# A change to a kernel

A Trainium2 kernel in Tile for eight cores. Each change is traced through the code before it is run; then its result is given, and at the end why.

## The inputs

From the reference program:

~~~python
D_MODEL = 1024
BATCH = 1
SEQ = 512
DEPTH = 2
DEC_BATCH = 1
DEC_SEQ = 512
PAST_LEN = 128
HEAD_DIM = 128
N_MEM = 256
MEM_HEADS = 4
MEM_WIDTH = MEM_HEADS * HEAD_DIM
DIL_GROUPS = ((128, 1), (512, 4), (2048, 16))
DIL_HEADS = 8
DIL_WIDTH = DIL_HEADS * HEAD_DIM
GLA_HEADS = 4
GLA_DK = D_MODEL // 2 // GLA_HEADS
GLA_DV = D_MODEL // GLA_HEADS
GLA_KW = GLA_HEADS * GLA_DK
GLA_VW = GLA_HEADS * GLA_DV
GLA_RANK = 16
GLA_TAU = 16.0
GLA_CHUNK = 64
BRANCH_A = DIL_WIDTH + MEM_WIDTH
BRANCH_B = GLA_VW + MEM_WIDTH
IN_A = 3 * len(DIL_GROUPS) * DIL_WIDTH + MEM_WIDTH + BRANCH_A
IN_B = 2 * GLA_KW + GLA_VW + 2 * GLA_RANK + MEM_WIDTH + BRANCH_B
N_A = (DEPTH + 1) // 2
N_B = DEPTH // 2
EPS = 1e-6
NEG = -1e30
kernel_name = 'hybrid_dilated_gla_memory_encoder'
F32 = jnp.float32
_drawn_inputs = setup_float32
def setup_float32(seed: int = 0) -> dict:
    key = jax.random.key(0)
    ks = jax.random.split(key, 24)
    def w(k, shape, fan_in):
        return jax.random.normal(k, shape, F32) * (fan_in ** -0.5)
    def gain(k, shape):
        return 1.0 + 0.02 * jax.random.normal(k, shape, F32)
    return {
        'x_prompt': jax.random.normal(ks[0], (BATCH, SEQ, D_MODEL), F32),
        'x_sample': jax.random.normal(ks[1], (DEC_BATCH, DEC_SEQ, D_MODEL), F32),
        'mem_prompt': jax.random.normal(ks[2], (BATCH, N_MEM, D_MODEL), F32),
        'mem_sample': jax.random.normal(ks[3], (DEC_BATCH, N_MEM, D_MODEL), F32),
        'a_ln': gain(ks[4], (N_A, D_MODEL)),
        'a_win': w(ks[5], (N_A, D_MODEL, IN_A), D_MODEL),
        'a_mln': gain(ks[6], (N_A, D_MODEL)),
        'a_wmem': w(ks[7], (N_A, D_MODEL, 2 * MEM_WIDTH), D_MODEL),
        'a_wout': w(ks[8], (N_A, BRANCH_A, D_MODEL), BRANCH_A),
        'b_ln': gain(ks[9], (N_B, D_MODEL)),
        'b_win': w(ks[10], (N_B, D_MODEL, IN_B), D_MODEL),
        'b_wg_f': w(ks[11], (N_B, GLA_RANK, GLA_KW), GLA_RANK),
        'b_bg_f': 0.1 * jax.random.normal(ks[12], (N_B, GLA_KW), F32),
        'b_wg_b': w(ks[13], (N_B, GLA_RANK, GLA_KW), GLA_RANK),
        'b_bg_b': 0.1 * jax.random.normal(ks[14], (N_B, GLA_KW), F32),
        'b_onorm': gain(ks[15], (N_B, GLA_DV)),
        'b_mln': gain(ks[16], (N_B, D_MODEL)),
        'b_wmem': w(ks[17], (N_B, D_MODEL, 2 * MEM_WIDTH), D_MODEL),
        'b_wout': w(ks[18], (N_B, BRANCH_B, D_MODEL), BRANCH_B),
        'lnf': gain(ks[19], (D_MODEL,)),
    }
def setup_float32(seed=0):
    import zlib
    import numpy as np
    out = dict(_drawn_inputs(seed))
    spreads = {}
    factors = {'a_ln': 8.0,
     'a_mln': 8.0,
     'b_ln': 3.149,
     'b_bg_f': 4.2,
     'b_bg_b': 11.96,
     'b_onorm': 55.752,
     'b_mln': 23.995,
     'lnf': 8.049}
    for name, (base, spread) in spreads.items():
        noise = np.random.default_rng([zlib.crc32(name.encode()), seed]).standard_normal(out[name].shape)
        drawn = base * np.exp(spread * noise) if base else spread * noise
        out[name] = __import__('jax').numpy.asarray(drawn.astype(out[name].dtype))
    for name, factor in factors.items():
        out[name] = (out[name] * factor).astype(out[name].dtype)
    return out
def setup_inputs():
    return {k: jnp.asarray(v).astype(jnp.bfloat16) for k, v in setup_float32(0).items()}
~~~

## The kernel

This version passes the check below. Parts that the changes do not touch are left out, as marked.

~~~python
import numpy as np
from concourse import bass, mybir
from concourse.libnrt import (
    PhysicalAddress,
    get_dma_mask_from_physical,
    logical_to_physical_core_id,
)
AF = mybir.ActivationFunctionType
OP = mybir.AluOpType
AX = mybir.AxisListType
ET = mybir.EngineType
F32 = mybir.dt.float32
F16 = mybir.dt.float16
BF16 = mybir.dt.bfloat16
D = 1024
EPS = 1e-6
INVS = 128.0 ** -0.5
# ... lines 18 to 30 left out
    dist = np.concatenate([d1, d23], 2).reshape(128, 3072).astype(np.float32)
# ... lines 32 to 46 left out
    free = get_dma_mask_from_physical(ps, pd) & ~taken
# ... lines 48 to 58 left out
def _group_send(tc, cc, sem, src_of, dst):
    for arm in tc.SwitchCoreId([ET.Pool], n=256):
        me, phys = _phys(arm)
        g0 = me - me % 4
        taken, tr = 0, []
        for j in range(4):
            m = _engines(phys[me], phys[g0 + j], taken, 4)
            taken |= m
            tr.append(_transfer(phys[g0 + j], m, sem.sem, src_of(j), dst(me % 4)))
        cc.remote_dma_fused(tr)
def kernel(tc, ins, outs):
    nc = tc.nc
    V, S, P, T = nc.vector, nc.scalar, nc.gpsimd, nc.tensor
# ... lines 72 to 80 left out
    with ExitStack() as st:
        cp = st.enter_context(tc.sbuf_pool(name="const", bufs=1))
        wp = st.enter_context(tc.sbuf_pool(name="work", bufs=2))
        r1 = st.enter_context(tc.sbuf_pool(name="r1", bufs=1, reuse_waits="tile"))
        r2 = st.enter_context(tc.sbuf_pool(name="r2", bufs=1))
        K = 1024
        p_z = st.enter_context(tc.psum_pool(name="pz", bufs=2))
        p_s = st.enter_context(tc.psum_pool(name="ps", bufs=2))
        p_t = st.enter_context(tc.psum_pool(name="pt", bufs=1))
        p_o = st.enter_context(tc.psum_pool(name="po", bufs=1))
        def zp():
            return p_z.tile([128, 512], F32, name="zp")
        def zp16():
            return p_z.tile([128, 8, 128], F16, name="zp")
        id32 = cp.tile([128, 128], F32, name="id32")
        nc.scalar.dma_start(out=id32[:], in_=id32_d[:, :])
        gsb = cp.tile([128, 4, 8], BF16, name="gsb")
        gain = lambda n: ins[n][0].rearrange("(p k) -> p k", k=8)
# ... lines 99 to 106 stand in the diff
        mt = cp.tile([128, 2, D], BF16, name="mt", tag="mt")
        xres = cp.tile([128, D], BF16, name="xres")
        for arm in tc.SwitchCoreId([ET.SP], n=256):
            me, _ = _phys(arm)
            xs = ins["x_prompt" if me < 4 else "x_sample"][0]
            xv = xs.rearrange("(u r) d -> u r d", r=4)
            for r in range(4):
                nc.sync.dma_start(out=xt[:, r, :], in_=xv[:, r, :])
        gf = cp.tile([128, 4, 8], F32, name="gf")
        V.tensor_copy(gf[:, 0, :], gsb[:, 0, :])
        id16 = cp.tile([128, 128], F16, name="id16")
        V.tensor_copy(id16[:], id32[:])
        idb = cp.tile([128, 128], BF16, name="idb")
        V.tensor_copy(idb[:], id32[:])
# ... lines 121 to 124 left out
        wv = cp.tile([128, 8, 3, 256], BF16, name="wv", tag="wv")
        wqk = cp.tile([128, 6, 8, 256], BF16, name="wqk", tag="wqk")
        wg = cp.tile([128, 8, 256], BF16, name="wg", tag="wg")
        wqm = cp.tile([128, 8, 128], BF16, name="wqm", tag="wqm")
        wgm = cp.tile([128, 8, 128], BF16, name="wgm")
        def ld(out, in_):
            nc.sync.dma_start(out=out, in_=in_)
# ... lines 132 to 139 left out
        dist = cp.tile([128, 4, 768], BF16, name="dist", tag="dist")
        wblr = cp.tile([128, 8, 32], BF16, name="wblr")
        wbvg = cp.tile([128, 8, 512], BF16, name="wbvg")
        wbm = cp.tile([128, 8, 2, 128], BF16, name="wbm")
        wgate = cp.tile([32, 2, 128], BF16, name="wgate")
        P.memset(wgate[:], 0.0)
        bgb = cp.tile([128, 2], BF16, name="bgb")
        onb = cp.tile([128, 256], BF16, name="onb")
        lnfb = cp.tile([128, D], BF16, name="lnfb")
        mk = cp.tile([128, 2, 128], F32, name="mk")
        with tc.manual_schedule(engines={ET.SP}):
# ... lines 151 to 191 left out
            wbq = cp.tile([128, 8, 2, 128], BF16, name="wbq", tag="mt")
            for c in range(2):
                ld(wbq[:, :, c, :], bwin[:, :, bass.ds(rr * 128 + 512 * c, 128)])
        V.tensor_copy(gf[:, 1:4, :], gsb[:, 1:4, :])
        bgf = cp.tile([128, 2], F32, name="bgf")
        V.tensor_copy(bgf[:], bgb[:])
        flip = [0]
        def evac(out, in_, scale=None, eng=None):
            flip[0] ^= 1
            if (flip[0] if eng is None else eng == "v"):
                if scale is None:
                    V.tensor_copy(out, in_)
                else:
                    V.tensor_scalar(out, in_, scale, None, OP.mult)
            else:
                if scale is None:
                    S.copy(out, in_)
                else:
                    S.activation(out, in_, AF.Copy, scale=scale)
# ... lines 211 to 221 stand in the diff
                S.activation(sq_junk[:], x[:, i, :], AF.Square, scale=1.0 / 32,
                             accum_out=ss[:])
            else:
# ... lines 225 to 231 stand in the diff
        def gain_mul(out, ps, gi, k0, k1):
            V.tensor_tensor(
                out, ps, gf[:, gi, k0:k1].unsqueeze(2).to_broadcast([128, k1 - k0, 128]),
                OP.mult)
# ... lines 236 to 267 stand in the diff
            for k in range(8):
                T.transpose(ps[:, k, :], t[:, :, k], id16[:])
            o = slice(128 * i, 128 * i + 128)
# ... lines 271 to 276 stand in the diff
                T.matmul(ps[0:n_out, :], w_of_k(k), rhs_of_k(k), start=k == 0, stop=k == 7)
            return ps
        vA = cp.tile([128, 4, 3, 256], F16, name="vA", tag="vA")
        def proj_v(r):
            for a, b in ((0, 2), (2, 3)):
                n = (b - a) * 256
                ps = zp()
                for k in range(8):
                    T.matmul(
                        ps[:, 0:n], hT[:, k, 128 * r : 128 * r + 128],
                        wv[:, k, a:b, :], start=k == 0, stop=k == 7,
                    )
                evac(vA[:, r, a:b, :], ps[:, 0:n].rearrange("p (g c) -> p g c", c=256), eng="s")
        ybA = cp.tile([128, 4, 2, 128], BF16, name="ybA", tag="ybA")
        ybH = cp.tile([128, 4, 128], BF16, name="ybH", tag="ybH")
# ... lines 292 to 300 left out
        def silu_gate(w_of_k, rhs, nm):
            ps = projT(w_of_k, 128, rhs)
            th = wp.tile([128, 512], F32, name="th")
            S.activation(th[:], ps[:], AF.Tanh, scale=0.5)
            sg = cp.tile([128, 512], F32, name=nm, tag=nm)
            V.scalar_tensor_tensor(sg[:], th[:], 1.0, ps[:], OP.add, OP.mult)
            return sg
        hTk = lambda k: hT[:, k, :]
        prs = {}
        def d1(hh, r):
            sl = slice(128 * r, 128 * r + 128)
            sc = p_s.tile([128, 1024], F32, name="sc")
# ... lines 313 to 320 left out
            nm = wp.tile([128, 1], F32, name="nm", bufs=4)
            V.tensor_reduce(nm[:], sb[:], AX.X, OP.max, negate=True)
            pr = wp.tile([128, 768], F16, name="pr")
            L = wp.tile([128, 1], F32, name="L", bufs=4)
# ... lines 325 to 332 left out
            pt = p_t.tile([128, 1024], F16, name="pt")
# ... lines 334 to 342 left out
            ov = p_o.tile([128, 512], F32, name="ov")
# ... lines 344 to 369 left out
        def m1(qT, kT):
            sc = p_s.tile([128, 1024], F32, name="sc")
            for i in range(4):
                T.matmul(sc[:, 256 * i : 256 * i + 256], qT[:, 128 * i : 128 * i + 128],
                         kT[:], start=True, stop=True)
            nm = wp.tile([128, 4], F32, name="nmm")
            V.tensor_reduce(nm[:], sc[:].rearrange("p (i m) -> p i m", i=4), AX.X, OP.max,
                            negate=True)
            pr = wp.tile([128, 4, 256], F16, name="prm", bufs=1)
            L = wp.tile([128, 4], F32, name="Lm")
            for i in range(4):
                S.activation(pr[:, i, :], sc[:, 256 * i : 256 * i + 256], AF.Exp,
                             bias=nm[:, i : i + 1], accum_out=L[:, i : i + 1])
            rl = wp.tile([128, 4], F32, name="rlm")
            V.reciprocal(rl[:], L[:])
            for i in range(4):
                V.tensor_scalar(pr[:, i, :], pr[:, i, :], rl[:, i : i + 1], 0.5, OP.mult,
                                OP.mult)
            return pr
        def m2(pr):
            pt = p_t.tile([128, 1024], F16, name="pt")
            for i in range(4):
                for t in range(2):
                    T.transpose(pt[:, 128 * (4 * t + i) : 128 * (4 * t + i) + 128],
                                pr[:, i, 128 * t : 128 * t + 128], id16[:])
            pts = wp.tile([128, 1024], F16, name="ptsm", bufs=1)
            evac(pts[:], pt[:], eng="s")
            return pts
        def m3(pts, vm, emit):
            ov = p_o.tile([128, 512], F32, name="ov")
            for t in range(2):
                T.matmul(ov[:], vm[:, t, :], pts[:, 512 * t : 512 * t + 512], start=t == 0,
                         stop=t == 1)
            emit(ov)
        def send(src_of, out, slot, nm):
            with tc.collective(replica_groups=CHIP, shared_outs=[out[:]], sems=1,
                               stream=nm) as cc:
                _group_send(tc, cc, cc.sems[0], src_of, slot)
                cc.wait_inc(cc.sems[0], 16, acquire=[out[:]])
        def emit_a(ov):
            for r in range(4):
                V.tensor_tensor(
                    ybA[:, :, 1, r::4],
                    ov[:, 128 * r : 128 * r + 128].rearrange("p (j x) -> p j x", j=4),
                    sgm[:, 128 * r : 128 * r + 128].rearrange("p (j x) -> p j x", j=4),
                    OP.mult,
                )
# ... lines 417 to 423 stand in the diff
                proj_qk(0, i)
            sg[0] = silu_gate(lambda k: wg[:, k, 0:128], hTk, "sg0")
            h0 = lambda r: d3(0, r, sg[0], ybA[:, :, 0, :])
            proj_v(0)
            d1(0, 0)
            proj_v(1)
            d1(0, 1)
            proj_v(2)
            d2(0, 0)
            proj_v(3)
# ... lines 434 to 453 left out
            ps = projT(lambda k: wqm[:, k, :], 128, hTk)
            qmA = cp.tile([128, 512], F16, name="qmA")
            evac(qmA[:], ps[:], INVS)
            d1(1, 1)
            kT_a, vm_a = mem_kv(0, wmem["a_wmem"])
            d2(1, 0)
            sg[1] = silu_gate(lambda k: wg[:, k, 128:256], hTk, "sg1")
            h1 = lambda r: d3(1, r, sg[1], ybH)
# ... lines 462 to 713 stand in the diff
            for arm in tc.SwitchCoreId([ET.Pool], n=256):
                me, phys = _phys(arm)
                near = phys[me] // 4 == phys[0] // 4
                m = _engines(phys[me], phys[0], 0, 16 if near else 8)
                if me == 0:
                    cc.wait_entry_barrier(synchronizes=[fin[:]])
                for h in range(2):
                    hs = slice(512 * h, 512 * h + 512)
                    if me:
                        cc.remote_dma_fused([_transfer(phys[0], m, sem[me // 4][h].sem,
                                                       ob[:, hs], fin[:, me, hs])])
                        continue
                    for g, (a, b) in enumerate(((1, 4), (4, 8))):
# ... lines 727 to 730 left out
        for arm in tc.SwitchCoreId([ET.SP], n=256):
            me, _ = _phys(arm)
            if me == 0:
                nc.sync.dma_start(out=outs[0][0, 0:128, :], in_=ob[:])
                for h in range(2):
                    hs = slice(512 * h, 512 * h + 512)
# ... lines 737 to 741 left out
~~~

## The check

Each version is built for the chip and then run in the instruction-level simulator with its race detector on. The run must end, and the outputs must be finite and agree with the reference within bounds. A version can fail by a data race, a semaphore race, a deadlock, NaN or inf, wrong values, a read of memory that it has not written, or a refusal by the build. The simulator fills memory that was never written with NaN and refuses most reads of bytes that still belong to an earlier tile. Tile gives a tile its slot at its first write; tiles of one tag take their slots in the order in which the code first writes them, while other ready work may be reordered; a deadlock over slots is found when the kernel is built.

## Change 1, to the kernel above

~~~diff
--- before.py
+++ after.py
@@ -99,8 +99,8 @@
         nc.scalar.dma_start(out=gsb[:, 0, :], in_=gain("a_ln"))
         wz = cp.tile([128, 512], BF16, name="wz")
         V.memset(wz[:], 0.0)
-        S.activation(wz[:, 0:1], wz[:, 0:1], AF.Exp)
-        V.memset(wz[:, 0:1], 0.0)
+        wa = cp.tile([128, 1], F32, name="wa")
+        S.activation(wa[:], wz[:, 0:1], AF.Exp)
         pid = nc.sync.partition_id()
         rr = nc.sync.snap(pid % 4)
         xt = r1.tile([128, 4, D], BF16, name="xt", offset=0)
@@ -211,11 +211,11 @@
         nhalf = cp.tile([128, 4], F32, name="nhalf")
         V.memset(nhalf[:], -0.5)
         sq_junk = cp.tile([128, D], BF16, name="sqj")
-        sq_junk2 = cp.tile([128, D], BF16, name="sqj2")
+        sq_junk2 = cp.tile([128, D], BF16, name="sqj2", tag="h2s")
         def rstd_of(rs, ms):
             V.tensor_scalar(rs, ms, EPS, None, OP.add)
             P.tensor_tensor(rs, rs, nhalf[:, 0 : rs.shape[1]], OP.pow)
-        def normed(x, i, nm, off, eng):
+        def normed(x, i, nm, tag, eng):
             ss = cp.tile([128, 1], F32, name=f"ss{nm}{i}")
             rs = cp.tile([128, 1], F32, name=f"rs{nm}{i}")
             if eng == "s":
@@ -225,7 +225,7 @@
                 V.scalar_tensor_tensor(sq_junk2[:], x[:, i, :], 1.0 / 1024, x[:, i, :],
                                        OP.mult, OP.mult, accum_out=ss[:])
             rstd_of(rs[:], ss[:])
-            t = r1.tile([128, 128, 8], F16, name=f"xh{nm}{i}", offset=off)
+            t = cp.tile([128, 128, 8], F16, name=f"xh{nm}{i}", tag=tag)
             V.tensor_scalar(t[:], x[:, i, :].rearrange("t (p k) -> t p k", k=8), rs[:],
                             None, OP.mult)
             return t
@@ -236,32 +236,54 @@
         hT = r2.tile([128, 8, 512], F16, name="hT", offset=0)
         def x_T():
             wps = zp()
-            for i in range(14):
+            for i in range(11):
                 T.matmul(wps[:], wz[:, 0:128], wz[:], start=True, stop=True)
-            xh = [normed(xt, r, "x", (8 + 2 * r) * K, "v" if r == 2 else "s") for r in range(4)]
-            for r in range(4):
+            ss = [cp.tile([128, 1], F32, name=f"ssx{r}") for r in range(4)]
+            rs = [cp.tile([128, 1], F32, name=f"rsx{r}") for r in range(4)]
+            xh = [r1.tile([128, 128, 8], F16, name=f"xhx{r}", offset=(8 + 2 * r) * K)
+                  for r in range(4)]
+            ps = {}
+            def rstd(r):
+                rstd_of(rs[r][:], ss[r][:])
+            def scale(r):
+                V.tensor_scalar(xh[r][:], xt[:, r, :].rearrange("t (p k) -> t p k", k=8),
+                                rs[r][:], None, OP.mult)
+            def tr(r):
+                ps[r] = (zp16(), p_t.tile([128, 8, 128], F16, name="pt"))
+                for k in range(8):
+                    T.transpose(ps[r][k > 4][:, k, :], xh[r][:, :, k], id16[:])
+            def out(r):
                 o = slice(128 * r, 128 * r + 128)
-                if r in (0, 2):
-                    ps = zp16()
-                    for k in range(8):
-                        T.transpose(ps[:, k, :], xh[r][:, :, k], id16[:])
-                    gain_mul(hT[:, :, o], ps[:], 0, 0, 8)
-                    continue
-                kk = 0 if r == 1 else 5
-                if kk:
-                    ps = p_t.tile([128, 8, 128], F16, name="pt")
-                    for k in range(kk):
-                        T.transpose(ps[:, k, :], xh[r][:, :, k], id16[:])
-                    gain_mul(hT[:, 0:kk, o], ps[:, 0:kk, :], 0, 0, kk)
-                ps = zp16()
-                for k in range(kk, 8):
-                    T.transpose(ps[:, k, :], xh[r][:, :, k], id16[:])
-                for k in range(kk, 8):
-                    S.activation(hT[:, k, o], ps[:, k, :], AF.Copy, scale=gf[:, 0, k : k + 1])
+                gain_mul(hT[:, 0:5, o], ps[r][0][:, 0:5, :], 0, 0, 5)
+                for k in range(5, 8):
+                    S.activation(hT[:, k, o], ps[r][1][:, k, :], AF.Copy,
+                                 scale=gf[:, 0, k : k + 1])
+            with tc.manual_schedule(engines={ET.DVE, ET.Activation, ET.Pool}):
+                for r in range(3):
+                    S.activation(sq_junk[:], xt[:, r, :], AF.Square, scale=1.0 / 32,
+                                 accum_out=ss[r][:])
+                rstd(0)
+                scale(0)
+                tr(0)
+                V.scalar_tensor_tensor(sq_junk2[:], xt[:, 3, :], 1.0 / 1024, xt[:, 3, :],
+                                       OP.mult, OP.mult, accum_out=ss[3][:])
+                rstd(1)
+                rstd(3)
+                scale(1)
+                tr(1)
+                out(0)
+                rstd(2)
+                scale(3)
+                out(1)
+                scale(2)
+                tr(3)
+                out(3)
+                tr(2)
+                out(2)
         hmT = [r2.tile([128, 8, 256], F16, name=f"hmT{i}", offset=(8 + 4 * i) * K) for i in range(2)]
         mh = {}
         def mem_norm(i):
-            mh[i] = normed(mt, i, "m", (16 + 2 * i) * K, "s")
+            mh[i] = normed(mt, i, "m", ("yrA", "yrG")[i], "s")
         def mem_T(i):
             t = mh[i]
             ps = zp16()
@@ -271,6 +293,10 @@
             gain_mul(hmT[0][:, :, o], ps[:], 1, 0, 8)
             for k in range(8):
                 S.activation(hmT[1][:, k, o], ps[:, k, :], AF.Copy, scale=gf[:, 3, k : k + 1])
+        grow = cp.tile([128, D], BF16, name="grow")
+        ld(grow[:], ins["b_ln"][0:1, :].to_broadcast([128, D]))
+        woa = r1.tile([128, 12, D], BF16, name="woa", offset=0)
+        ld(woa[:], ins["a_wout"][0].rearrange("(b p) n -> p b n", p=128))
         def projT(w_of_k, n_out, rhs_of_k):
             ps = zp()
             for k in range(8):
@@ -417,7 +443,6 @@
         yrA = cp.tile([128, 4, 2, 128], BF16, name="yrA", tag="yrA")
         yrH = cp.tile([128, 4, 128], BF16, name="yrH", tag="yrH")
         sg = [None, None]
-        woa = r1.tile([128, 12, D], BF16, name="woa", offset=0)
         with tc.manual_schedule(engines={ET.PE}):
             x_T()
             for i in range(6):
@@ -462,252 +487,274 @@
             h1(0)
             d2(1, 1)
             prm = m1(qmA, kT_a)
-            ld(woa[:], ins["a_wout"][0].rearrange("(b p) n -> p b n", p=128))
             sgm = silu_gate(lambda k: wgm[:, k, :], hTk, "sgm")
             h1(1)
             d1(1, 2)
             ptm = m2(prm)
             d1(1, 3)
             m3(ptm, vm_a, emit_a)
+            send(lambda j: ybA[:, j, :, :], yrA, lambda m: yrA[:, m, :, :], "ya")
             kT_b, vm_b = mem_kv(1, wmem["b_wmem"])
             d2(1, 2)
             h1(2)
             d2(1, 3)
             h1(3)
-        send(lambda j: ybA[:, j, :, :], yrA, lambda m: yrA[:, m, :, :], "ya")
-        send(lambda j: ybH[:, j, :], yrH, lambda m: yrH[:, m, :], "yh")
-        wob = cp.tile([128, 12, D], BF16, name="wob", tag="wqk")
-        ld(wob[:], ins["b_wout"][0].rearrange("(b p) n -> p b n", p=128))
-        def out_proj(res_id, res, blocks, wo, nm):
-            xo = p_s.tile([128, 1024], F32, name="sc")
-            early, late = blocks
+            send(lambda j: ybH[:, j, :], yrH, lambda m: yrH[:, m, :], "yh")
+            wob = cp.tile([128, 12, D], BF16, name="wob", tag="wqk")
+            ld(wob[:], ins["b_wout"][0].rearrange("(b p) n -> p b n", p=128))
             hs = [slice(0, 512), slice(512, 1024)]
-            for h in hs:
-                T.matmul(xo[:, h], res_id, res[:, h], start=True, stop=False)
-                for l, row in early:
-                    T.matmul(xo[:, h], l, wo[:, row, h], start=False, stop=False)
-            ss = cp.tile([128, 2], F32, name=f"sso{nm}")
-            for i, h in enumerate(hs):
-                for n, (l, row) in enumerate(late):
-                    T.matmul(xo[:, h], l, wo[:, row, h], start=False, stop=n == len(late) - 1)
-                S.activation(sq_junk[:, h], xo[:, h], AF.Square, scale=1.0 / 32,
-                             accum_out=ss[:, i : i + 1])
-            rs = cp.tile([128, 1], F32, name=f"rso{nm}")
-            V.tensor_scalar(rs[:], ss[:, 0:1], ss[:, 1:2], EPS, OP.add, OP.add)
-            return xo, rs, P.tensor_tensor(rs[:], rs[:], nhalf[:, 0:1], OP.pow)
-        xo, rs2, rs2_i = out_proj(
-            idb[:], xres,
-            ([(yrA[:, s, 0, :], 2 * s) for s in range(4)]
-             + [(yrA[:, s, 1, :], 8 + s) for s in range(4)],
-             [(yrH[:, s, :], 2 * s + 1) for s in range(4)]),
-            woa, "a")
-        kt = r1.tile([128, 2, 4, 4, 128], BF16, name="kt", offset=0)
-        i0 = P.memset(kt[:], 0.0)
-        tc.add_manual_dep(
-            i0.ins, rs2_i.ins.name,
-            mybir.DependencyInfo(mybir.DependencyClass.NoSync, mybir.DependencyReason.DATA),
-            reason="the norm goes first on Pool")
-        xh2 = cp.tile([128, 128, 8], F16, name="xh2", tag="dist")
-        i1 = V.tensor_scalar(xh2[:, 0:64, :],
-                             xo[:, 0:512].rearrange("t (p k) -> t p k", k=8), rs2[:], None,
-                             OP.mult)
-        i2 = S.activation(xh2[:, 64:128, :],
-                          xo[:, 512:1024].rearrange("t (p k) -> t p k", k=8), AF.Copy,
-                          scale=rs2[:])
-        tc.declare_no_dep(i2.ins, i1.ins, reason="they read different PSUM banks")
-        h2s = cp.tile([128, 8, 128], F16, name="h2s", tag="h2s")
-        psa, psb = zp16(), zp16()
-        for k in range(8):
-            T.transpose((psa if k < 5 else psb)[:, k, :], xh2[:, :, k], id16[:])
-        gain_mul(h2s[:, 0:5, :], psa[:, 0:5, :], 2, 0, 5)
-        for k in range(5, 8):
-            S.activation(h2s[:, k, :], psb[:, k, :], AF.Copy, scale=gf[:, 2, k : k + 1])
-        h2T = cp.tile([128, 4, 8, 128], F16, name="h2T", tag="wv")
-        send(lambda j: h2s[:], h2T, lambda m: h2T[:, m, :, :], "h")
-        x2 = cp.tile([128, D], F32, name="x2", tag="wg")
-        V.tensor_copy(x2[:, 0:512], xo[:, 0:512])
-        S.copy(x2[:, 512:1024], xo[:, 512:1024])
-        h2k = lambda k: h2T[:, :, k, :]
-        ps = projT(lambda k: wblr[:, k, :], 32, h2k)
-        lrT = cp.tile([32, 512], F16, name="lrT", tag="qk04")
-        V.tensor_copy(lrT[:], ps[0:32, :])
-        ab = r1.tile([128, 2, 512], F32, name="ab", offset=8 * K)
-        mn = r1.tile([128, 2, 512], F32, name="mn", offset=12 * K)
-        for d in range(2):
-            ps = zp()
-            T.matmul(ps[:], wgate[:, d, :], lrT[:], start=True, stop=True)
-            S.activation(ab[:, d, :], ps[:], AF.Abs, bias=bgf[:, d : d + 1])
-            V.tensor_scalar(mn[:, d, :], ps[:], bgf[:, d : d + 1], 0.0, OP.add, OP.min)
-        S.activation(ab[:], ab[:], AF.Exp, scale=-1.0)
-        S.activation(ab[:], ab[:], AF.Ln, bias=1.0)
-        Pf = cp.tile([128, 512], F32, name="Pf")
-        Pb = cp.tile([128, 544], F32, name="Pb")
-        P.memset(Pb[:, 0:1], 0.0)
-        V.tensor_tensor_scan(Pf[:], mn[:, 0, :], ab[:, 0, :], 0.0, OP.add, OP.subtract)
-        V.tensor_tensor_scan(Pb[:, 1:513], mn[:, 1, :], ab[:, 1, :], 0.0, OP.add, OP.subtract)
-        qB = cp.tile([128, 512], BF16, name="qB", tag="qk00")
-        kB = cp.tile([128, 512], BF16, name="kB", tag="qk01")
-        ps = projT(lambda k: wbq[:, k, 0, :], 128, h2k)
-        evac(qB[:], ps[:], INVS, eng="s")
-        ps = projT(lambda k: wbq[:, k, 1, :], 128, h2k)
-        evac(kB[:], ps[:], eng="s")
-        ex = r1.tile([128, 2, 512], F32, name="ex", offset=20 * K)
-        s32 = lambda ap: ap.rearrange("p (s i) -> p s i", i=32)
-        rhof = Pf[:, 15:512:32]
-        rhob = Pb[:, 16:512:32]
-        V.tensor_tensor(s32(ex[:, 0, :]), s32(Pf[:]),
-                        rhof.unsqueeze(2).to_broadcast([128, 16, 32]), OP.subtract)
-        V.tensor_tensor(s32(ex[:, 1, :]), rhob.unsqueeze(2).to_broadcast([128, 16, 32]),
-                        s32(Pb[:, 0:512]), OP.subtract)
-        tab = cp.tile([128, 180], F32, name="tab")
-        v4 = lambda ap: ap.rearrange("p (c s) -> p c s", s=4)
-        rf, rb = v4(rhof), v4(rhob)
-        q4 = lambda ap: ap.unsqueeze(3).to_broadcast([128, 4, 4, 4])
-        k4 = lambda ap: ap.unsqueeze(2).to_broadcast([128, 4, 4, 4])
-        F4 = lambda d: tab[:, 64 * d : 64 * d + 64].rearrange("p (c a s) -> p c a s", a=4, s=4)
-        G = lambda i: v4(tab[:, 128 + 12 * i : 140 + 12 * i])
-        V.tensor_tensor(F4(0), q4(rf), k4(rf), OP.subtract)
-        V.tensor_tensor(F4(1), k4(rb), q4(rb), OP.subtract)
-        b3 = lambda ap: ap.unsqueeze(2).to_broadcast([128, 3, 4])
-        endf = Pf[:, 127:384:128]
-        begb = Pb[:, 128:512:128]
-        V.tensor_tensor(G(0), rf[:, 1:4, :], b3(endf), OP.subtract)
-        V.tensor_tensor(G(1), b3(endf), rf[:, 0:3, :], OP.subtract)
-        V.tensor_tensor(G(2), b3(begb), rb[:, 0:3, :], OP.subtract)
-        V.tensor_tensor(G(3), rb[:, 1:4, :], b3(begb), OP.subtract)
-        dcy = tab[:, 176:180]
-        V.tensor_tensor(dcy[:, 0:2], Pf[:, 255:384:128], Pf[:, 127:256:128], OP.subtract)
-        V.tensor_tensor(dcy[:, 2:4], Pb[:, 256:512:128], Pb[:, 128:384:128], OP.subtract)
-        eq = cp.tile([128, 2, 512], BF16, name="eq", tag="sg0")
-        ek = cp.tile([128, 2, 512], F32, name="ek", tag="dist")
-        qt = cp.tile([128, 2, 512], BF16, name="qt", tag="sg1")
-        k0 = cp.tile([128, 2, 512], F32, name="k0", tag="vA")
-        for d in range(2):
-            S.activation(ek[:, d, :], ex[:, d, :], AF.Exp, scale=-1.0 / 16)
-            S.activation(eq[:, d, :], ex[:, d, :], AF.Exp, scale=1.0 / 16)
-        S.activation(tab[:], tab[:], AF.Exp, scale=1.0 / 16)
-        for d in range(2):
-            V.tensor_tensor(k0[:, d, :], ek[:, d, :], kB[:], OP.mult)
-        V.tensor_tensor(qt[:], eq[:], qB[:].unsqueeze(1).to_broadcast([128, 2, 512]), OP.mult)
-        qin = cp.tile([128, 2, 384], BF16, name="qin")
-        kin = cp.tile([128, 2, 384], BF16, name="kin")
-        s12 = lambda i: tab[:, 128 + 12 * i : 140 + 12 * i].unsqueeze(2).to_broadcast([128, 12, 32])
-        V.tensor_tensor(s32(kin[:, 0, :]), s32(k0[:, 0, 0:384]), s12(1), OP.mult)
-        V.tensor_tensor(s32(kin[:, 1, :]), s32(k0[:, 1, 128:512]), s12(3), OP.mult)
-        V.tensor_tensor(s32(qin[:, 0, :]), s32(qt[:, 0, 128:512]), s12(0), OP.mult)
-        V.tensor_tensor(s32(qin[:, 1, :]), s32(qt[:, 1, 0:384]), s12(2), OP.mult)
-        k0v = k0[:].rearrange("p d (c s i) -> p d c s i", s=4, i=32)
-        for a in range(4):
+            def nodep(later, first):
+                for x in later:
+                    tc.declare_no_dep(x.ins, first.ins, reason="they use different PSUM banks")
+            def out_res(res_id, res):
+                xo = p_s.tile([128, 1024], F32, name="sc")
+                for h in hs:
+                    T.matmul(xo[:, h], res_id, res[:, h], start=True, stop=False)
+                return xo
+            def out_early(xo, blocks, wo):
+                for h in hs:
+                    for l, row in blocks:
+                        T.matmul(xo[:, h], l, wo[:, row, h], start=False, stop=False)
+            def out_late(xo, blocks, wo, grow, xg, nm):
+                ss = cp.tile([128, 2], F32, name=f"sso{nm}")
+                mm = [[T.matmul(xo[:, h], l, wo[:, row, h], start=False, stop=n == len(blocks) - 1)
+                       for n, (l, row) in enumerate(blocks)] for h in hs]
+                sq = [S.activation(sq_junk[:, h], xo[:, h], AF.Square, scale=1.0 / 32,
+                                   accum_out=ss[:, i : i + 1]) for i, h in enumerate(hs)]
+                gm = [V.tensor_tensor(xg[:, h], xo[:, h], grow[:, h], OP.mult) for h in hs]
+                nodep([gm[0]], sq[1])
+                rs = cp.tile([128, 1], F32, name=f"rso{nm}")
+                V.tensor_scalar(rs[:], ss[:, 0:1], ss[:, 1:2], EPS, OP.add, OP.add)
+                return rs, P.tensor_tensor(rs[:], rs[:], nhalf[:, 0:1], OP.pow)
+            xo = out_res(idb[:], xres)
+            out_early(xo, [(yrA[:, s, 0, :], 2 * s) for s in range(4)]
+                      + [(yrA[:, s, 1, :], 8 + s) for s in range(4)], woa)
+            xg = cp.tile([128, D], F32, name="xg", tag="k0x")
+            rs2, rs2_i = out_late(xo, [(yrH[:, s, :], 2 * s + 1) for s in range(4)], woa, grow, xg,
+                                  "a")
+            kt = r1.tile([128, 2, 4, 4, 128], BF16, name="kt", offset=0)
+            i0 = P.memset(kt[:], 0.0)
+            tc.add_manual_dep(
+                i0.ins, rs2_i.ins.name,
+                mybir.DependencyInfo(mybir.DependencyClass.NoSync, mybir.DependencyReason.DATA),
+                reason="the norm goes first on Pool")
+            xh2 = cp.tile([128, 128, 8], F16, name="xh2", tag="dist")
+            xgv = xg[:].rearrange("t (p k) -> t p k", k=8)
+            V.tensor_scalar(xh2[:, 0:80, :], xgv[:, 0:80, :], rs2[:], None, OP.mult)
+            S.activation(xh2[:, 80:128, :], xgv[:, 80:128, :], AF.Copy, scale=rs2[:])
+            h2s = cp.tile([128, 8, 128], F16, name="h2s", tag="h2s")
+            psa, psb = zp16(), zp16()
+            for k in range(8):
+                T.transpose((psa if k < 5 else psb)[:, k, :], xh2[:, :, k], id16[:])
+            V.tensor_copy(h2s[:, 0:5, :], psa[:, 0:5, :])
+            S.copy(h2s[:, 5:8, :], psb[:, 5:8, :])
+            h2T = cp.tile([128, 4, 8, 128], F16, name="h2T", tag="wv")
+            send(lambda j: h2s[:], h2T, lambda m: h2T[:, m, :, :], "h")
+            x2 = cp.tile([128, D], F32, name="x2", tag="wg")
+            x2a = V.tensor_copy(x2[:, 0:512], xo[:, 0:512])
+            x2b = S.copy(x2[:, 512:1024], xo[:, 512:1024])
+            nodep([x2b], x2a)
+            h2k = lambda k: h2T[:, :, k, :]
+            xo = out_res(id32[:], x2)
+            wps = zp()
+            for i in range(8):
+                T.matmul(wps[:], wz[:, 0:128], wz[:], start=True, stop=True)
+            first = lambda: tc.high_priority()
+            qB = cp.tile([128, 512], BF16, name="qB", tag="qk00")
+            kB = cp.tile([128, 512], BF16, name="kB", tag="qk01")
+            ps = projT(lambda k: wblr[:, k, :], 32, h2k)
+            lrT = cp.tile([32, 512], F16, name="lrT", tag="qk04")
+            V.tensor_copy(lrT[:], ps[0:32, :])
+            ps = projT(lambda k: wbq[:, k, 1, :], 128, h2k)
+            evac(kB[:], ps[:], eng="s")
+            ab = r1.tile([128, 2, 512], F32, name="ab", offset=8 * K)
+            mn = r1.tile([128, 2, 512], F32, name="mn", offset=12 * K)
             for d in range(2):
-                s0, s1 = (0, a + 1) if d == 0 else (a, 4)
+                ps = zp()
+                T.matmul(ps[:], wgate[:, d, :], lrT[:], start=True, stop=True)
+                with first():
+                    if d == 0:
+                        S.activation(ab[:, d, :], ps[:], AF.Abs, bias=bgf[:, d : d + 1])
+                    V.tensor_scalar(mn[:, d, :], ps[:], bgf[:, d : d + 1], 0.0, OP.add, OP.min)
+                    if d == 1:
+                        S.activation(ab[:, d, :], ps[:], AF.Abs, bias=bgf[:, d : d + 1])
+            Pf = cp.tile([128, 512], F32, name="Pf")
+            Pb = cp.tile([128, 544], F32, name="Pb")
+            P.memset(Pb[:, 0:1], 0.0)
+            with first():
+                for d in range(2):
+                    S.activation(ab[:, d, :], ab[:, d, :], AF.Exp, scale=-1.0)
+                for d in range(2):
+                    S.activation(ab[:, d, :], ab[:, d, :], AF.Ln, bias=1.0)
+                V.tensor_tensor_scan(Pf[:], mn[:, 0, :], ab[:, 0, :], 0.0, OP.add, OP.subtract)
+                V.tensor_tensor_scan(Pb[:, 1:513], mn[:, 1, :], ab[:, 1, :], 0.0, OP.add,
+                                     OP.subtract)
+            ps = projT(lambda k: wbq[:, k, 0, :], 128, h2k)
+            evac(qB[:], ps[:], INVS, eng="s")
+            with first():
+                ex = r1.tile([128, 2, 512], F32, name="ex", offset=20 * K)
+                s32 = lambda ap: ap.rearrange("p (s i) -> p s i", i=32)
+                rhof = Pf[:, 15:512:32]
+                rhob = Pb[:, 16:512:32]
+                V.tensor_tensor(s32(ex[:, 0, :]), s32(Pf[:]),
+                                rhof.unsqueeze(2).to_broadcast([128, 16, 32]), OP.subtract)
+                V.tensor_tensor(s32(ex[:, 1, :]), rhob.unsqueeze(2).to_broadcast([128, 16, 32]),
+                                s32(Pb[:, 0:512]), OP.subtract)
+                tab = cp.tile([128, 180], F32, name="tab")
+                v4 = lambda ap: ap.rearrange("p (c s) -> p c s", s=4)
+                rf, rb = v4(rhof), v4(rhob)
+                q4 = lambda ap: ap.unsqueeze(3).to_broadcast([128, 4, 4, 4])
+                k4 = lambda ap: ap.unsqueeze(2).to_broadcast([128, 4, 4, 4])
+                F4 = lambda d: tab[:, 64 * d : 64 * d + 64].rearrange("p (c a s) -> p c a s", a=4, s=4)
+                G = lambda i: v4(tab[:, 128 + 12 * i : 140 + 12 * i])
+                V.tensor_tensor(F4(0), q4(rf), k4(rf), OP.subtract)
+                V.tensor_tensor(F4(1), k4(rb), q4(rb), OP.subtract)
+                b3 = lambda ap: ap.unsqueeze(2).to_broadcast([128, 3, 4])
+                endf = Pf[:, 127:384:128]
+                begb = Pb[:, 128:512:128]
+                V.tensor_tensor(G(0), rf[:, 1:4, :], b3(endf), OP.subtract)
+                V.tensor_tensor(G(1), b3(endf), rf[:, 0:3, :], OP.subtract)
+                V.tensor_tensor(G(2), b3(begb), rb[:, 0:3, :], OP.subtract)
+                V.tensor_tensor(G(3), rb[:, 1:4, :], b3(begb), OP.subtract)
+                dcy = tab[:, 176:180]
+                V.tensor_tensor(dcy[:, 0:2], Pf[:, 255:384:128], Pf[:, 127:256:128], OP.subtract)
+                V.tensor_tensor(dcy[:, 2:4], Pb[:, 256:512:128], Pb[:, 128:384:128], OP.subtract)
+                eq = cp.tile([128, 2, 512], BF16, name="eq", tag="sg0")
+                ek = cp.tile([128, 2, 512], F32, name="ek", tag="dist")
+                qt = cp.tile([128, 2, 512], BF16, name="qt", tag="sg1")
+                k0 = cp.tile([128, 2, 512], F32, name="k0", tag="vA")
+                for d in range(2):
+                    S.activation(ek[:, d, :], ex[:, d, :], AF.Exp, scale=-1.0 / 16)
+                    S.activation(eq[:, d, :], ex[:, d, :], AF.Exp, scale=1.0 / 16)
+                S.activation(tab[:], tab[:], AF.Exp, scale=1.0 / 16)
+                for d in range(2):
+                    V.tensor_tensor(k0[:, d, :], ek[:, d, :], kB[:], OP.mult)
+                V.tensor_tensor(qt[:], eq[:], qB[:].unsqueeze(1).to_broadcast([128, 2, 512]), OP.mult)
+                qin = cp.tile([128, 2, 384], BF16, name="qin")
+                kin = cp.tile([128, 2, 384], BF16, name="kin")
+                s12 = lambda i: tab[:, 128 + 12 * i : 140 + 12 * i].unsqueeze(2).to_broadcast([128, 12, 32])
+                V.tensor_tensor(s32(kin[:, 0, :]), s32(k0[:, 0, 0:384]), s12(1), OP.mult)
+                V.tensor_tensor(s32(kin[:, 1, :]), s32(k0[:, 1, 128:512]), s12(3), OP.mult)
+                P.tensor_tensor(s32(qin[:, 0, :]), s32(qt[:, 0, 128:512]), s12(0), OP.mult)
+                P.tensor_tensor(s32(qin[:, 1, :]), s32(qt[:, 1, 0:384]), s12(2), OP.mult)
+                k0v = k0[:].rearrange("p d (c s i) -> p d c s i", s=4, i=32)
+                for a in range(4):
+                    for d in range(2):
+                        s0, s1 = (0, a + 1) if d == 0 else (a, 4)
+                        (P if s1 - s0 == 1 else V).tensor_tensor(
+                            kt[:, d, a, :, 32 * s0 : 32 * s1].rearrange("p c (s i) -> p c s i", i=32),
+                            k0v[:, d, :, s0:s1, :],
+                            F4(d)[:, :, a, s0:s1].unsqueeze(3).to_broadcast([128, 4, s1 - s0, 32]),
+                            OP.mult)
+            ybM = cp.tile([128, 4, 128], BF16, name="ybM", tag="ybH")
+            ybG = cp.tile([128, 4, 2, 128], BF16, name="ybG", tag="ybA")
+            vB = cp.tile([128, 4, 256], BF16, name="vB")
+            sgo = r1.tile([128, 4, 256], F32, name="sgo", offset=16 * K)
+            onf = cp.tile([128, 256], F32, name="onf", tag="qk03")
+            V.tensor_scalar(onf[:], onb[:], 0.5, None, OP.mult)
+            def val_gate(c):
+                ps = zp()
+                for k in range(8):
+                    T.matmul(ps[:], h2T[:, c, k, :], wbvg[:, k, :], start=k == 0, stop=k == 7)
+                S.copy(vB[:, c, :], ps[:, 0:256])
+                th = wp.tile([128, 512], F32, name="th")
+                S.activation(th[:, 0:256], ps[:, 256:512], AF.Tanh, scale=0.5)
+                V.scalar_tensor_tensor(sgo[:, c, :], th[:, 0:256], 1.0, ps[:, 256:512], OP.add,
+                                       OP.mult)
+                P.tensor_tensor(sgo[:, c, :], sgo[:, c, :], onf[:], OP.mult)
+            def emit_b(ov):
                 V.tensor_tensor(
-                    kt[:, d, a, :, 32 * s0 : 32 * s1].rearrange("p c (s i) -> p c s i", i=32),
-                    k0v[:, d, :, s0:s1, :],
-                    F4(d)[:, :, a, s0:s1].unsqueeze(3).to_broadcast([128, 4, s1 - s0, 32]),
-                    OP.mult)
-        ybM = cp.tile([128, 4, 128], BF16, name="ybM", tag="ybH")
-        ybG = cp.tile([128, 4, 2, 128], BF16, name="ybG", tag="ybA")
-        ps = projT(lambda k: wbm[:, k, 0, :], 128, h2k)
-        qmB = cp.tile([128, 512], F16, name="qmB", tag="qk02")
-        evac(qmB[:], ps[:], INVS, eng="s")
-        sgmb = silu_gate(lambda k: wbm[:, k, 1, :], h2k, "sgmb")
-        def emit_b(ov):
-            V.tensor_tensor(
-                ybM[:], ov[:].rearrange("p (j t) -> p j t", j=4),
-                sgmb[:].rearrange("p (j t) -> p j t", j=4), OP.mult,
-            )
-        m3(m2(m1(qmB, kT_b)), vm_b, emit_b)
-        yrM = cp.tile([128, 4, 128], BF16, name="yrM", tag="yrM")
-        send(lambda j: ybM[:, j, :], yrM, lambda m: yrM[:, m, :], "ym")
-        vB = cp.tile([128, 4, 256], BF16, name="vB")
-        sgo = r1.tile([128, 4, 256], F32, name="sgo", offset=16 * K)
-        onf = cp.tile([128, 256], F32, name="onf", tag="qk03")
-        V.tensor_scalar(onf[:], onb[:], 0.5, None, OP.mult)
-        for c in range(4):
-            ps = zp()
-            for k in range(8):
-                T.matmul(ps[:], h2T[:, c, k, :], wbvg[:, k, :], start=k == 0, stop=k == 7)
-            S.copy(vB[:, c, :], ps[:, 0:256])
-            th = wp.tile([128, 512], F32, name="th")
-            S.activation(th[:, 0:256], ps[:, 256:512], AF.Tanh, scale=0.5)
-            V.scalar_tensor_tensor(sgo[:, c, :], th[:, 0:256], 1.0, ps[:, 256:512], OP.add,
-                                   OP.mult)
-            P.tensor_tensor(sgo[:, c, :], sgo[:, c, :], onf[:], OP.mult)
-        kc = cp.tile([128, 2, 3, 128], BF16, name="kc")
-        ptb = p_t.tile([128, 1024], BF16, name="pt")
-        for d in range(2):
-            for c in range(3):
-                o = 384 * d + 128 * c
-                T.transpose(ptb[:, o : o + 128], kin[:, d, 128 * c : 128 * c + 128], idb[:])
-        S.copy(kc[:], ptb[:, 0:768].rearrange("p (d c i) -> p d c i", d=2, c=3))
-        Sb = cp.tile([128, 2, 3, 256], BF16, name="Sb")
-        Sf = cp.tile([128, 2, 3, 256], F32, name="Sf", tag="wv")
-        for step in range(3):
+                    ybM[:], ov[:].rearrange("p (j t) -> p j t", j=4),
+                    sgmb[:].rearrange("p (j t) -> p j t", j=4), OP.mult,
+                )
+            ps = projT(lambda k: wbm[:, k, 0, :], 128, h2k)
+            qmB = cp.tile([128, 512], F16, name="qmB", tag="qk02")
+            evac(qmB[:], ps[:], INVS, eng="s")
+            val_gate(0)
+            prm = m1(qmB, kT_b)
+            sgmb = silu_gate(lambda k: wbm[:, k, 1, :], h2k, "sgmb")
+            val_gate(1)
+            ptm = m2(prm)
+            val_gate(2)
+            m3(ptm, vm_b, emit_b)
+            yrM = cp.tile([128, 4, 128], BF16, name="yrM", tag="yrM")
+            send(lambda j: ybM[:, j, :], yrM, lambda m: yrM[:, m, :], "ym")
+            val_gate(3)
+            kc = cp.tile([128, 2, 3, 128], BF16, name="kc")
+            ptb = p_t.tile([128, 1024], BF16, name="pt")
             for d in range(2):
-                c = step if d == 0 else 2 - step
-                ps = zp()
-                T.matmul(ps[:, 0:256], kc[:, d, c, :], vB[:, c + d, :], start=True, stop=True)
-                if step == 0:
-                    V.tensor_copy(Sf[:, d, step, :], ps[:, 0:256])
-                else:
-                    dc = dcy[:, step - 1 : step] if d == 0 else dcy[:, 4 - step : 5 - step]
-                    V.scalar_tensor_tensor(Sf[:, d, step, :], Sf[:, d, step - 1, :], dc,
-                                           ps[:, 0:256], OP.mult, OP.add)
-                S.copy(Sb[:, d, step, :], Sf[:, d, step, :])
-        att = cp.tile([128, 2, 512], BF16, name="att", tag="sgm")
-        for d in range(2):
-            sc = zp()
+                for c in range(3):
+                    o = 384 * d + 128 * c
+                    T.transpose(ptb[:, o : o + 128], kin[:, d, 128 * c : 128 * c + 128], idb[:])
+            S.copy(kc[:], ptb[:, 0:768].rearrange("p (d c i) -> p d c i", d=2, c=3))
+            Sb = cp.tile([128, 2, 3, 256], BF16, name="Sb")
+            Sf = cp.tile([128, 2, 3, 256], F32, name="Sf", tag="wv")
+            att = cp.tile([128, 2, 512], BF16, name="att", tag="sgm")
+            def state(step):
+                for d in range(2):
+                    c = step if d == 0 else 2 - step
+                    ps = zp()
+                    T.matmul(ps[:, 0:256], kc[:, d, c, :], vB[:, c + d, :], start=True, stop=True)
+                    if step == 0:
+                        V.tensor_copy(Sf[:, d, step, :], ps[:, 0:256])
+                    else:
+                        dc = dcy[:, step - 1 : step] if d == 0 else dcy[:, 4 - step : 5 - step]
+                        V.scalar_tensor_tensor(Sf[:, d, step, :], Sf[:, d, step - 1, :], dc,
+                                               ps[:, 0:256], OP.mult, OP.add)
+                    S.copy(Sb[:, d, step, :], Sf[:, d, step, :])
+            def intra(d):
+                sc = p_o.tile([128, 512], F32, name="ov")
+                for c in range(4):
+                    for a in range(4):
+                        o = 128 * c + 32 * a
+                        T.matmul(sc[:, o : o + 32], kt[:, d, a, c, :], qt[:, d, o : o + 32],
+                                 start=True, stop=True)
+                V.tensor_tensor(
+                    att[:, d, :].rearrange("p (c i) -> p c i", c=4),
+                    sc[:].rearrange("p (c i) -> p c i", c=4),
+                    mk[:, d, :].unsqueeze(1).to_broadcast([128, 4, 128]), OP.mult)
+            state(0)
+            intra(0)
+            state(1)
+            intra(1)
+            state(2)
+            og = p_s.tile([128, 1024], F32, name="sc")
+            for c in (1, 2, 0, 3):
+                mm = [(att[:, 0, 128 * c : 128 * c + 128], vB[:, c, :]),
+                      (att[:, 1, 128 * c : 128 * c + 128], vB[:, c, :])]
+                if c > 0:
+                    mm.append((qin[:, 0, 128 * (c - 1) : 128 * c], Sb[:, 0, c - 1, :]))
+                if c < 3:
+                    mm.append((qin[:, 1, 128 * c : 128 * c + 128], Sb[:, 1, 2 - c, :]))
+                for i, (l, r_) in enumerate(mm):
+                    T.matmul(og[:, 256 * c : 256 * c + 256], l, r_, start=i == 0,
+                             stop=i == len(mm) - 1)
+            sso = cp.tile([128, 4], F32, name="ssg")
+            rso = cp.tile([128, 4], F32, name="rsg")
             for c in range(4):
-                for a in range(4):
-                    o = 128 * c + 32 * a
-                    T.matmul(sc[:, o : o + 32], kt[:, d, a, c, :], qt[:, d, o : o + 32],
-                             start=True, stop=True)
-            V.tensor_tensor(
-                att[:, d, :].rearrange("p (c i) -> p c i", c=4),
-                sc[:].rearrange("p (c i) -> p c i", c=4),
-                mk[:, d, :].unsqueeze(1).to_broadcast([128, 4, 128]), OP.mult)
-        og = p_s.tile([128, 1024], F32, name="sc")
-        for c in range(4):
-            mm = [(att[:, 0, 128 * c : 128 * c + 128], vB[:, c, :]),
-                  (att[:, 1, 128 * c : 128 * c + 128], vB[:, c, :])]
-            if c > 0:
-                mm.append((qin[:, 0, 128 * (c - 1) : 128 * c], Sb[:, 0, c - 1, :]))
-            if c < 3:
-                mm.append((qin[:, 1, 128 * c : 128 * c + 128], Sb[:, 1, 2 - c, :]))
-            for i, (l, r_) in enumerate(mm):
-                T.matmul(og[:, 256 * c : 256 * c + 256], l, r_, start=i == 0,
-                         stop=i == len(mm) - 1)
-        sso = cp.tile([128, 4], F32, name="ssg")
-        rso = cp.tile([128, 4], F32, name="rsg")
-        for c in range(4):
-            S.activation(sq_junk[:, 0:256], og[:, 256 * c : 256 * c + 256], AF.Square,
-                         scale=1.0 / 16, accum_out=sso[:, c : c + 1])
-        rstd_of(rso[:], sso[:])
-        yg = cp.tile([128, 4, 256], BF16, name="yg", tag="h2s")
-        ptb = p_t.tile([128, 1024], BF16, name="pt")
-        for c in range(4):
-            V.scalar_tensor_tensor(yg[:, c, :], og[:, 256 * c : 256 * c + 256],
-                                   rso[:, c : c + 1], sgo[:, c, :], OP.mult, OP.mult)
-            for b in range(2):
-                o = 256 * c + 128 * b
-                T.transpose(ptb[:, o : o + 128], yg[:, c, 128 * b : 128 * b + 128], idb[:])
-            evac(ybG[:, c, :, :],
-                 ptb[:, 256 * c : 256 * c + 256].rearrange("p (b t) -> p b t", b=2), eng="s")
-        yrG = cp.tile([128, 4, 2, 128], BF16, name="yrG", tag="yrG")
-        send(lambda j: ybG[:, j, :, :], yrG, lambda m: yrG[:, m, :, :], "yg")
-        xo, rs3, _ = out_proj(
-            id32[:], x2,
-            ([(yrM[:, s, :], 8 + s) for s in range(4)],
-             [(yrG[:, s, b, :], 2 * s + b) for s in range(4) for b in range(2)]),
-            wob, "b")
-        ob = cp.tile([128, D], BF16, name="ob", tag="sg0")
-        fin = r2.tile([128, 8, D], BF16, name="fin", offset=0)
-        xl = cp.tile([128, D], F32, name="xl", tag="k0x")
-        for h in range(2):
-            hs = slice(512 * h, 512 * h + 512)
-            V.tensor_tensor(xl[:, hs], xo[:, hs], lnfb[:, hs], OP.mult)
-        V.tensor_scalar(ob[:, 0:512], xl[:, 0:512], rs3[:], None, OP.mult)
-        S.activation(ob[:, 512:1024], xl[:, 512:1024], AF.Copy, scale=rs3[:])
+                S.activation(sq_junk[:, 0:256], og[:, 256 * c : 256 * c + 256], AF.Square,
+                             scale=1.0 / 16, accum_out=sso[:, c : c + 1])
+            rstd_of(rso[:], sso[:])
+            yg = cp.tile([128, 4, 256], BF16, name="yg", tag="h2s")
+            ptb = p_t.tile([128, 1024], BF16, name="pt")
+            for c in range(4):
+                V.scalar_tensor_tensor(yg[:, c, :], og[:, 256 * c : 256 * c + 256],
+                                       rso[:, c : c + 1], sgo[:, c, :], OP.mult, OP.mult)
+                for b in range(2):
+                    o = 256 * c + 128 * b
+                    T.transpose(ptb[:, o : o + 128], yg[:, c, 128 * b : 128 * b + 128], idb[:])
+                evac(ybG[:, c, :, :],
+                     ptb[:, 256 * c : 256 * c + 256].rearrange("p (b t) -> p b t", b=2), eng="s")
+            yrG = cp.tile([128, 4, 2, 128], BF16, name="yrG", tag="yrG")
+            send(lambda j: ybG[:, j, :, :], yrG, lambda m: yrG[:, m, :, :], "yg")
+            out_early(xo, [(yrM[:, s, :], 8 + s) for s in range(4)], wob)
+            ob = cp.tile([128, D], BF16, name="ob", tag="sg0")
+            fin = r2.tile([128, 8, D], BF16, name="fin", offset=0)
+            xl = cp.tile([128, D], F32, name="xl", tag="k0x")
+            rs3, _ = out_late(xo, [(yrG[:, s, b, :], 2 * s + b) for s in range(4) for b in range(2)],
+                              wob, lnfb, xl, "b")
+            V.tensor_scalar(ob[:, 0:512], xl[:, 0:512], rs3[:], None, OP.mult)
+            S.activation(ob[:, 512:1024], xl[:, 512:1024], AF.Copy, scale=rs3[:])
         with tc.collective(replica_groups=CHIP, shared_outs=[fin[:]], sems=4,
                            stream="f") as cc:
             sem = [cc.sems[0:2], cc.sems[2:4]]
~~~

### Trace

1. The diff, hunk by hunk.
 - Warm-up: the Exp result goes to a new `wa` [128,1] F32, and the second memset of `wz` is dropped.
 - `sq_junk2` takes tag `h2s`. `normed` takes a tag in place of an offset.
 - `x_T`: 11 warm-up matmuls. Tiles `xhx0..3` sit in `r1` at 8K to 16K, with a split over `zp16()` and `pt` and a manual order on DVE, Activation and Pool.
 - `mem_norm` uses tags `yrA` and `yrG`.
 - New `grow` [128,1024] BF16. `woa` moves further up, and its load moves above the `x_T()` call.
 - The tail moves into the PE manual block. `out_proj` becomes `out_res`, `out_early` and `out_late`; `xg` takes tag `k0x`, and `nodep`, which calls `declare_no_dep`, is called at two places.
 - `xo` for layer b opens early. `first()` sets priority, some multiplies go to Pool, `val_gate` calls interleave, `intra` uses `ov`, and the `og` order changes to (1,2,0,3).

2. Warm-up. `V.memset(wz[:], 0.0)` writes all of `wz` before `S.activation(wa[:], wz[:, 0:1], AF.Exp)` reads it. The old Exp put 1.0 into column 0, so the second memset was needed; now `wz` stays zero. Nothing reads `wa`, and the warm-up PSUM tiles are not read either. This place is clean.

3. `x_T`, PSUM slots. `pz` has two slots and `pt` one. `wps` takes A. tr(0) takes B and pt; tr(1) takes A and pt; tr(3) takes B and pt; tr(2) takes A and pt. Can the manual orders lock? PE stops in tr(1) at k=5 until out(0)'s three Activation reads free pt. Activation's list is three Squares, then out(0), out(1), out(3), out(2), so out(0) needs only tr(0). On DVE, out(0) comes after scale(1), which needs rs1 alone (DVE add, Pool pow). tr(3) wants B after out(0)'s `gain_mul` and pt after out(1); on DVE scale(3) precedes out(1), and out(1) needs tr(1). tr(2) needs scale(2), A after out(1), and pt after out(3). Every arrow points back, so there is no cycle.

4. `x_T`, indices. `ps[r][k > 4]` sends k=0..4 to the zp tile and k=5..7 to pt. out(r) reads `ps[r][0][:, 0:5, :]` and `ps[r][1][:, k, :]` for 5..7. Each `ss[r]` has one writer: r=0..2 from Square with scale 1/32 (so 1/1024), r=3 from DVE with 1/1024. All eight k of `hT` are written for each r.

5. `woa` moved. It covers 12 x 1024 x 2 = 24576 bytes at offset 0, over `xt` (0 to 8K) and `xhx` (8K to 16K). Its `ld` stands in the code before `xhx` is first written. Does `woa` take the bytes first, so that `xhx` waits for readers that need `hT`? The slot is given at the first write, and that write needs 0 to 8K, held by `xt`. `xt` is free only after its last read, scale(2). By then scale(0), scale(1) and scale(3) have already written their tiles, and scale(2) itself writes `xhx2`, so all four hold their bytes before `woa` can be placed. `woa` then waits for tr(2). The names differ, so the order within one tag does not bind them. The layout comes out as xt, xhx, woa without a cycle, provided placement follows readiness, which the check states. This remains the spot most dependent on the builder.

6. `mh` tags. A [128,128,8] F16 tile is 2048 bytes, as are `yrA` and `yrG`. `yrA = cp.tile(...)` stands earlier, but its first write is the send, after `mem_norm`. Could a peer write `yrA` while `mem_T(0)` still reads `mh[0]`? `send` names `shared_outs=[out[:]]`, and a collective has ready signals that peers wait for; `h2T` reuses `wv` by the same route. The calls of `mem_norm` are in left-out lines, and `mem_kv(0, ...)` precedes the ya send.

7. Tag `h2s`: `sq_junk2` is written only in `x_T`, since `mem_norm` passes "s"; then come `h2s` and `yg`. Tag `k0x`: `xg`, then `xl`, 4096 bytes each; any earlier user is left out. Space: 2 KiB leaves with `sqj2` and 2 KiB comes with `grow`, so growth is only `wa`.

8. `out_late` values. Old: xo*rs, transposed, times gain row p*8+k. New: `xg = xo*grow` with `grow` the row of `b_ln`, then times rs, transposed, copied. Feature n = p*8+k in both, and the sum of squares is still of `xo` before the gain. The split 0:80 and 80:128 of `xgv` covers all 1024 columns. For layer b, `lnfb` plays the same part, as before.

9. `declare_no_dep`. `nodep([gm[0]], sq[1])`: gm[0] reads columns 0:512 (bank 0), sq[1] reads 512:1024 (bank 1). The Trainium skill says different banks are clean, but same bank and quadrant collides even read against read. gm[0] against sq[0] on bank 0 is not released, nor is gm[1] against sq[1]. `nodep([x2b], x2a)`: x2b is on bank 1, x2a on bank 0. Does x2b meet gm[1] on bank 1? That pair is not declared free, so its edge stands. The pairs named are exactly the disjoint ones.

10. Second `xo`. It holds one `sc` slot from `out_res(id32[:], x2)` to the end. m1's `sc` takes the slot of the first `xo`, free after the x2 copies; `og` needs a slot while `xo` is open. Slots come from a free pool, so `og` takes m1's slot after its Exp reads. No other tile shares those banks, so the partial sums survive.

11. `og` order: c=0 starts in bank 0 after c=1 has stopped, so clearing the bits touches finished columns only. `intra` writes `ov` after m3's emit has freed it.

12. Pool work: `qin` and two `kt` products read `qt`, `tab` and `k0`, all SBUF, which Pool may use. `kt`'s memset is on Pool behind rs2; the products depend on it. `sgo` (16K) and `ex` (20K) follow the release of `woa`. The sends inside the PE block read `ybA` after `emit_a`; ybH goes after h1(3). PE reads `yrA` only in `out_early`, and no send waits for later PE work.

13. Forecast: no certain fault was found. The riskiest new access is the early `ld(woa[:], ...)` over `xt` and `xhx`; it closes because `scale(2)` is both the last read of `xt` and the last first-write of `xhx`. A slot deadlock there is the main residue, then a bank conflict around `gm`. The version is expected to pass.

Verdict before the run: it passes the check (chance of passing: 70 in 100).

### Result

The version deadlocked.

~~~text
concourse.bass_interp.DeadlockException: Deadlock detected!
Tile h2T_3087 (needed by I-3089, InstRemoteDMABroadcastHostgenTriggerAnt from kernel.py::431) is waiting for a slot of tag 'wv' of pool 'const' (bufs=1); all of that tag's slots are held by wv_1162.
Tile yrA_1749 (needed by I-2446, InstRemoteDMABroadcastHostgenTriggerAnt from kernel.py::431) is waiting for a slot of tag 'yrA' (without tag= or offset=, a tile's tag is its name) of pool 'const' (bufs=1); all of that tag's slots are held by xhm0_2084.
Tile yrG_3949 (needed by I-3951, InstRemoteDMABroadcastHostgenTriggerAnt from kernel.py::431) is waiting for a slot of tag 'yrG' (without tag= or offset=, a tile's tag is its name) of pool 'const' (bufs=1); all of that tag's slots are held by xhm1_2091.
Tile woa_1744 (needed by I-1745, InstDMACopy from kernel.py::131) is waiting for a slot of tag 'offset=0 bytes=24576 bufs=1 align_bytes=32' of pool 'r1' (bufs=1); live tiles on the bytes of that tag's free slots: xt_128.
Tile wob_3031 (needed by I-3032, InstDMACopy from kernel.py::131) is waiting for a slot of tag 'wqk' of pool 'const' (bufs=1); all of that tag's slots are held by wqk_1163.
If the tiles on a line above must be live at the same time, raise bufs= for their tag or give some of them another tag.
If tiles on the same bytes must be live at the same time, give one of them other bytes, for example with offset= or a larger ring window.
Core 0, ins I-1784, InstTensorScalarPtr from kernel.py::249 deadlocked waiting for instruction I-1745, InstDMACopy from kernel.py::131 to start in instruction I-1784
Core 0, ins I-1787, InstMatmult from kernel.py::254 deadlocked waiting for instruction I-1784, InstTensorScalarPtr from kernel.py::249 to complete in instruction I-1787
Core 0, ins I-1788, InstMatmult from kernel.py::254 deadlocked waiting for instruction I-1784, InstTensorScalarPtr from kernel.py::249 to complete in instruction I-1788
[cut]
~~~

## Trying a fix

`woa_1744`, needed by the load I-1745, waits for live `xt_128`. I-1784, a TensorScalarPtr of `scale` in `x_T`, waits for I-1745, and the matmults I-1787 and I-1788, transposes of `tr`, wait for I-1784. `woa` covers 12 x 1024 x 2 = 24576 bytes from 0: `xt` at 0 to 8K and `xhx0` to `xhx3` at 8K to 16K. Overlapping offset tiles keep their first writes in program order. The change put `ld(woa[:], ...)` above the call `x_T()`, so each `xhx` write follows `woa`, while `woa` needs the reads of `xt` that those same writes make. Step 5 let readiness decide. The load must follow `x_T()` in the code; directly after it stays earliest. The `wv`, `wqk`, `yrA` and `yrG` lines likely follow from the stopped PE order. `kt`, `ab`, `mn`, `ex`, `sgo` and `fin` are written after their predecessors.

~~~diff
--- before.py
+++ after.py
@@ -297,5 +297,4 @@
         ld(grow[:], ins["b_ln"][0:1, :].to_broadcast([128, D]))
         woa = r1.tile([128, 12, D], BF16, name="woa", offset=0)
-        ld(woa[:], ins["a_wout"][0].rearrange("(b p) n -> p b n", p=128))
         def projT(w_of_k, n_out, rhs_of_k):
             ps = zp()
@@ -446,4 +445,5 @@
         with tc.manual_schedule(engines={ET.PE}):
             x_T()
+            ld(woa[:], ins["a_wout"][0].rearrange("(b p) n -> p b n", p=128))
             for i in range(6):
                 proj_qk(0, i)
~~~

The first writes on these bytes become `xt`, `xhx0` to `xhx3`, `woa`. `woa` then waits only for the scales and the transposes, none of which needs it. No byte of space is added, and the load remains ahead of the projections. The first fault may hide another: `yrA` and `yrG` share slots with `xhm0` and `xhm1`, whose readers rest on left-out lines, and the simulator has not yet run the sends and the relaxed dependencies. Passing is likelier than not. Chance of passing: 80 in 100.

The patched version passed the check.

The pass confirms the cycle and its cure: `scale` no longer waits for the load, and the other slot lines went with it. The chip was not tried. "The load must follow `x_T()`" is too strong: by the rule it need only follow `scale(2)`, the last first write of an `xhx` tile. “`woa` then waits only for the scales and the transposes” leaves out the three Squares and the `scalar_tensor_tensor` on `xt[:, 3, :]`: they read `xt` too, so the load waits for them as well, and none of them needs it. Only the coded place ahead of `x_T()` is given up. No other printed place needed mending for the check to pass.

## Why change 1 failed

The rule belongs to Tile: of tiles placed by offset that overlap, it keeps the first writes in program order, each waiting for the last use of the tiles written earlier on its bytes. The check prints the order for one tag; this is its counterpart for shared bytes, whatever the names.

Before the change `woa` was also declared ahead of `x_T()`, but its `ld(woa[:], ...)` came later, after `m1`. The first write counts, so that place protected the `xhx` tiles.

On a chip. The build stops while the instructions are being ordered, so no program exists and nothing reaches a chip.

The trace in hindsight. Step 5 went wrong. It asked the right question, "Does `woa` take the bytes first", and closed it with "The names differ, so the order within one tag does not bind them" and "provided placement follows readiness, which the check states". The check says only that other ready work may be reordered; it does not say that tiles on shared bytes are placed by readiness, and Tile does not place them so. Set against the old position of the load, the reversal of order was visible.

Step 3's "which needs rs1 alone" is false as well: `scale` also waited for `woa`. Its order of the PSUM slots holds, since the patched version keeps it, but its "no cycle" covers only those slots and the manual orders. Step 9's "exactly the disjoint ones" is too strong, though harmless: `gm[1]` and `sq[0]` use different banks too and were not released. Step 13 rests on step 5, though it did name a slot deadlock there as the main residue.

To carry over. When a load into a large tile at a fixed offset moves earlier in the code, list every tile whose bytes it overlaps and whose first write now comes later. If some use of an older tile that the load must wait for is such a write, or has to come after one, the load and that write wait on each other.
